# Two-layer hybrid convolution and state-space encoder with dense and expert feed-forward

A Trainium2 kernel in raw Bass, and a series of changes to it. Each change is traced through the code, then its result is given.

Weights stream as numbered units: SP loads unit n into one of six `raw` slots, ACT copies it to a high part in `whi`, DVE subtracts to get the low part in `wlo`, and PE multiplies both parts and adds one to `unit_used`. The semaphores `raw_full`, `hi_ready`, `lo_ready` and `unit_used` order that ring, and each consumer waits for an absolute count. Two mixers run, the first followed by a dense feed-forward loop and the second by a mixture of experts; GpSimd builds the rotation tables used for the state-space part. In the expert loop each of `n_over + E` items gathers tokens through `PM`, runs gate, up and down products, scales the result by `gslot` into `ysc`, and combines it through `PT`. Matmul results sit in the eight banks of `ps`, and per-step semaphores such as `e_pt`, `e_y` and `f_out` order their readers and writers.

## The inputs

The reference program's inputs, by name, type and shape:

~~~text
x: float32 [1, 256, 1024]
norm_mix: float32 [2, 1024]
w_in: float32 [2, 1024, 5632]
b_in: float32 [2, 5632]
conv_w: float32 [2, 3, 1024]
w_conv_out: float32 [2, 1024, 1024]
ssm_a_re: float32 [2, 32, 64]
ssm_a_im: float32 [2, 32, 64]
ssm_log_dt: float32 [2, 32]
ssm_b_re: float32 [2, 32, 64, 16]
ssm_b_im: float32 [2, 32, 64, 16]
ssm_c_re: float32 [2, 32, 16, 64]
ssm_c_im: float32 [2, 32, 16, 64]
ssm_d: float32 [2, 512]
w_glu: float32 [2, 512, 2048]
w_o: float32 [2, 1024, 1024]
norm_ffn: float32 [2, 1024]
dense_w_gate: float32 [1, 1024, 3584]
dense_w_up: float32 [1, 1024, 3584]
dense_w_down: float32 [1, 3584, 1024]
router_w: float32 [1, 1024, 8]
router_b: float32 [1, 8]
moe_w_gate: float32 [1, 8, 1024, 3584]
moe_w_up: float32 [1, 8, 1024, 3584]
moe_w_down: float32 [1, 8, 3584, 1024]
norm_final: float32 [1024]
~~~

## The kernel

This version passes the check below. Parts that the changes do not touch are left out, as marked.

~~~python
import concourse.bass as bass
from concourse import mybir
from contextlib import ExitStack
def hybrid_encoder_kernel(
    nc, x, norm_mix, w_in, b_in, conv_w, w_conv_out, ssm_a_re, ssm_a_im, ssm_log_dt,
    ssm_b_re, ssm_b_im, ssm_c_re, ssm_c_im, ssm_d, w_glu, w_o, norm_ffn,
    dense_w_gate, dense_w_up, dense_w_down, router_w, router_b,
    moe_w_gate, moe_w_up, moe_w_down, norm_final, out,
):
    F32, F32R, I32, U32 = mybir.dt.float32, mybir.dt.float32r, mybir.dt.int32, mybir.dt.uint32
    ALU, ACT, AX = mybir.AluOpType, mybir.ActivationFunctionType, mybir.AxisListType
    P = 128
    T = x.shape[1]
    D = x.shape[2]
    L = w_in.shape[0]
    KC = D // P
    TH = T // P
    F = dense_w_gate.shape[2]
    E = moe_w_gate.shape[1]
    NS = ssm_a_re.shape[2]
    G = ssm_a_re.shape[1]
    CG = ssm_b_re.shape[3]
    DS = G * CG
    NST = G * NS // P
    NU = DS // P
    H = T // 2
    HALF = 2048
    NB = F // 512
    RMS_EPS = 1e-6
    PV_B, PV_CONV, PV_NM, PV_NF, PV_D, PV_AR, PV_AI = 0, 44, 68, 76, 84, 88, 104
    PV_ROWS = 120
    PV_DT = PV_ROWS
    PV_N = PV_ROWS + NST
    KINDS = (["u"] * 2 + ["c", "v"] * 4 + ["b"] * 4 + ["gc"] * 4 + ["gs"] * 4
             + ["o"] * 4 + ["G"] * 2 + ["V"] * 2 + ["w"] * 4)
    NSTEP = len(KINDS)
    INDEX = [KINDS[:s].count(k) for s, k in enumerate(KINDS)]
    AT = {(k, i): s for s, (k, i) in enumerate(zip(KINDS, INDEX))}
    COL0 = {"b": 0, "c": D, "v": 2 * D, "u": 3 * D, "gc": 3 * D + DS, "gs": 4 * D + DS}
    BY_ACT = ("u", "c", "gc", "gs", "G")
    FFN_STEPS = 6 * NB
    BASE = [0, NSTEP + FFN_STEPS]
    MOE0 = 2 * NSTEP + FFN_STEPS
    ITEM = 6 * NB
    RAW, SPL = 6, 3
    BU_AT = [3 + 2 * q for q in range(8)]
    Y_AT = [7 + 2 * q for q in range(8)]
    GELU_AT = [14, 22]
    YSPLIT_AT = 24
    PAIR = [(q, q + 4) if q < 4 else (q + 4, q + 8) for q in range(8)]
    STAT_BANK = [7, 7, 3, 7]
    def bank_of(s):
        return (s % 2) * 2 + (s // 2) % 2
    ctx = ExitStack()
    with ctx:
        def sb(name, shape, dt=F32):
            return ctx.enter_context(nc.sbuf_tensor(name, shape, dt))
        def sem(name):
            return ctx.enter_context(nc.semaphore(name))
# ... lines 60 to 62 left out
        FR = sb("fr", [P, 4 * 2048], F32R)
        used = [0]
        FP = sb("fp", [P, 18192 + 256])
        def take(n):
            used[0] += n
            return FP[:, used[0] - n:used[0]]
        def v3(ap, a):
            return ap.rearrange("p (a n) -> p a n", a=a)
# ... lines 71 to 104 left out
        PM, PT = v3(regZ[:, 1536:1792], TH), regZ[:, 1792:2048]
# ... lines 106 to 116 left out
        KL = L * NST
# ... lines 118 to 122 left out
        rw = sb("rw", [P, KC, E])
        nst = sb("nst", [P, 16])
        moe = sb("moe", [P, 64 + 16 * 8])
        rkI = v3(sb("rki", [P, 2 * 12])[:, :], 2)
        gI = v3(sb("gi", [P, 2 * 12])[:, :], 2)
        meta = sb("meta", [P, 4], I32)
        gcur = sb("gcur", [P, 2])
        gslot = sb("gslot", [P, 1])
        zb = sb("zb", [P, 12])
        ps = ctx.enter_context(nc.psum_tensor("ps", [P, 8, 512], F32))
        raw_full = [sem(f"raw_full{i}") for i in range(RAW)]
        hi_ready, lo_ready, unit_used = sem("hi_ready"), sem("lo_ready"), sem("unit_used")
        x_in, par_in, bc_in, out_done = sem("x_in"), sem("par_in"), sem("bc_in"), sem("out_done")
        late_in, zero_ready = sem("late_in"), sem("zero_ready")
        consts = sem("consts")
        pool_chain, dve_chain, act_chain = sem("pool_chain"), sem("dve_chain"), sem("act_chain")
        ldt_ready = sem("ldt_ready")
        xt_ps, pv_ps, pv_ready, x_copied = sem("xt_ps"), sem("pv_ps"), sem("pv_ready"), sem("x_copied")
        coef_ready, bprep, cprep, bt_ps, ct_ps, bct_ready = (
            sem(n) for n in ("coef_ready", "bprep", "cprep", "bt_ps", "ct_ps", "bct_ready"))
        sq_ready, stat_ps, diag_ready, bc_ps, hf_ready, hh_ready, hl_ready = (
            sem(n) for n in ("sq_ready", "stat_ps", "diag_ready", "bc_ps", "hf_ready", "hh_ready", "hl_ready"))
        free_act, free_dve = sem("free_act"), sem("free_dve")
        gate_ready, ph_ready, pl_ready = sem("gate_ready"), sem("ph_ready"), sem("pl_ready")
        tab_ready, bu_ps, rot_done, z_ready, s_ready, y_ps, yd_done, gin_ready, gact_ready, gelu_done = (
            sem(n) for n in ("tab_ready", "bu_ps", "rot_done", "z_ready", "s_ready", "y_ps", "yd_done",
                             "gin_ready", "gact_ready", "gelu_done"))
# ... lines 150 to 161 left out
        def psum_free(l, s):
            if KINDS[s] in BY_ACT:
                return free_act, l * sum(k in BY_ACT for k in KINDS) + sum(k in BY_ACT for k in KINDS[:s + 1])
            return free_dve, (l * sum(k not in BY_ACT for k in KINDS)
                              + sum(k not in BY_ACT for k in KINDS[:s + 1]))
        def wait_for(eng, pair):
            eng.wait_ge(pair[0], pair[1])
        def half_unit(n0, rounds):
            return n0 if rounds is None else rounds * RAW + n0
        def split_hi(act, n0, rounds=None):
            slot, n = n0 % RAW, half_unit(n0, rounds)
            fills = 16 * (n0 // RAW + 1)
            act.wait_ge(raw_full[slot], fills if rounds is None else rounds * 16 + fills)
            if n0 >= SPL:
                act.wait_ge(unit_used, n - (SPL - 1))
            act.activation(whi[:, slot % SPL, :], raw[:, slot, :], ACT.Copy).then_inc(hi_ready, 1)
        def split_lo(dve, n0, rounds=None):
            slot, n = n0 % RAW, half_unit(n0, rounds)
            dve.wait_ge(hi_ready, n + 1)
            dve.tensor_tensor(wlo[:, slot % SPL, :], raw[:, slot, :],
                              whi[:, slot % SPL, :].bitcast(F32), ALU.subtract).then_inc(lo_ready, 1)
        def load(sp, n0, rounds, src, pattern, k):
            slot, n = n0 % RAW, half_unit(n0, rounds)
            if n0 >= RAW:
                sp.wait_ge(lo_ready, n - (RAW - 1))
            sp.dma_start(raw[:, slot, :].rearrange("p (k n) -> p k n", k=k),
                         src.rearrange(pattern, p=P)).then_inc(raw_full[slot], 16)
        block = ctx.enter_context(nc.Block())
        @block.sync
        def _(sp):
            sp.dma_start(xin, x[0].rearrange("(h p) d -> p h d", p=P)).then_inc(x_in, 16)
            def mixer_loads(l):
                for s, (kind, i) in enumerate(zip(KINDS, INDEX)):
                    n = BASE[l] + s
                    if kind in COL0:
                        c0 = COL0[kind] + 256 * i
                        src, k = w_in[l, :, c0:c0 + 256], 8
                    elif kind == "o":
                        src, k = w_conv_out[l, :, 256 * i:256 * i + 256], 8
                    elif kind == "w":
                        src, k = w_o[l, :, 256 * i:256 * i + 256], 8
                    else:
                        c0 = 512 * i + (D if kind == "G" else 0)
                        src, k = w_glu[l, :, c0:c0 + 512], 4
                    load(sp, n, None, src, "(k p) n -> p k n", k)
            def ffn_load(n, rounds, name, b, i):
                if name == "d":
                    src = dense_w_down[0, bass.ds(b * 512 + i * 256, 256), :]
                    load(sp, n, rounds, src, "(k p) n -> p k n", 2)
                else:
                    w = dense_w_gate if name == "g" else dense_w_up
                    load(sp, n, rounds, w[0, :, bass.ds(b * 512 + i * 256, 256)], "(k p) n -> p k n", 8)
# ... lines 214 to 224 left out
                def ld(n, rounds, name, b, i):
                    if name == "d":
                        src = moe_w_down[0, bass.ds(e, 1), bass.ds(b * 512 + i * 256, 256), :]
                        k = 2
                    else:
                        w = moe_w_gate if name == "g" else moe_w_up
                        src = w[0, bass.ds(e, 1), 512 * i:512 * i + 512, bass.ds(b * 512, 512)]
                        k = 4
                    load(sp, n, rounds, src, "a (k p) n -> p (a k) n", k)
# ... lines 234 to 240 left out
            with sp.Fori(0, E) as e:
                item_loads(e, e)
            sp.wait_ge(r_meta, 1)
            n_over = sp.value_load(meta[0:1, 0:1], min_val=0, max_val=3)
            with sp.If(n_over > 0):
                with sp.Fori(0, n_over) as r:
                    e = sp.value_load(meta[0:1, bass.ds(r + 1, 1)], min_val=0, max_val=E - 1)
                    item_loads(r + E, e)
            for j in range(2):
                slot = (MOE0 + j) % RAW
                sp.wait_ge(lo_ready, n_over * ITEM + (MOE0 + E * ITEM + j - (RAW - 1)))
                sp.dma_start(raw[:, slot, 0:16], w_o[0, 0:P, 0:16]).then_inc(raw_full[slot], 16)
            for h in range(TH):
                sp.wait_ge(fin_ready, h + 1)
                sp.dma_start(out[0, h * P:h * P + P, :], fin[:, h, :]).then_inc(out_done, 16)
            sp.wait_ge(out_done, 16 * TH)
        @block.gpsimd
        def _(pool):
            n_chain = [0]
            def link(ins):
                n_chain[0] += 1
                ins.then_inc(pool_chain, 1)
                pool.wait_ge(pool_chain, n_chain[0])
            link(pool.memset(ident[:, :], 0.0))
            pool.affine_select(out=ident[:, :], in_=ident[:, :], compare_op=ALU.not_equal, fill=1.0,
# ... lines 266 to 273 left out
            def table(l):
# ... lines 275 to 277 left out
                for k in range(7):
# ... lines 279 to 283 left out
                    for t0 in range(0, NST, m):
# ... lines 285 to 295 left out
                        link(pool.tensor_tensor(s1, s1, tmp, ALU.add))
                pool.nop().then_inc(tab_ready, 1)
            pool.wait_ge(coef_ready, 1)
            for l in range(L):
# ... lines 300 to 302 left out
                for q in range(8):
                    m0, m1 = PAIR[q]
                    buf = q % 2
                    C = cosT[:, m0:m1 + 1:4, :].unsqueeze(2).to_broadcast([P, 2, 2, H])
                    S = sinT[:, m0:m1 + 1:4, :].unsqueeze(2).to_broadcast([P, 2, 2, H])
                    def q4(ap):
                        return ap.rearrange("p (a b n) -> p a b n", a=2, b=2)
# ... lines 310 to 322 left out
                if l + 1 < L:
                    pool.wait_ge(y_ps, 8 * (l + 1))
                    for i, (w, c) in enumerate(((ssm_b_re, ssm_c_re), (ssm_b_im, ssm_c_im))):
                        pool.dma_start(braw[i], w[l + 1].rearrange("(m g) n c -> (g n) m c", g=2)).then_inc(late_in, 16)
                        pool.dma_start(craw[i], c[l + 1].rearrange("(j g) c n -> (g c) j n", j=NU)).then_inc(late_in, 16)
            pool.wait_ge(y_ps, 8 * L)
            pool.dma_start(gfin, norm_final.rearrange("(a n) -> a n", a=1).to_broadcast([P, D])).then_inc(late_in, 16)
# ... lines 330 to 332 left out
        def _(act):
            n_chain = [0]
            def link(ins):
                n_chain[0] += 1
                ins.then_inc(act_chain, 1)
                act.wait_ge(act_chain, n_chain[0])
            vst = v3(regU[:, 0:256], 2)
            for l in range(L):
                rows = [(PV_B, b_in[l], 44), (PV_NM, norm_mix[l], KC), (PV_NF, norm_ffn[l], KC), (PV_D, ssm_d[l], NU)]
                for r0, src, k in rows:
                    act.dma_start(vst[r0:r0 + k, l, :], src.rearrange("(r p) -> r p", p=P)).then_inc(par_in, 16)
                act.dma_start(vst[PV_CONV:PV_CONV + 24, l, :],
                              conv_w[l].rearrange("w (r p) -> (w r) p", p=P)).then_inc(par_in, 16)
                for r0, src in ((PV_AR, ssm_a_re), (PV_AI, ssm_a_im)):
                    act.dma_start(vst[r0:r0 + NST, l, :],
                                  src[l].rearrange("(r g) n -> r (g n)", g=2)).then_inc(par_in, 16)
                act.dma_start(ytmp[0:NST, 2 * l:2 * l + 2], ssm_log_dt[l].rearrange("(r g) -> r g", g=2)).then_inc(par_in, 16)
            for i, (w, c) in enumerate(((ssm_b_re, ssm_c_re), (ssm_b_im, ssm_c_im))):
                act.dma_start(braw[i], w[0].rearrange("(m g) n c -> (g n) m c", g=2)).then_inc(bc_in, 16)
                act.dma_start(craw[i], c[0].rearrange("(j g) c n -> (g c) j n", j=NU)).then_inc(bc_in, 16)
            act.dma_start(rw[:, :, :], router_w[0].rearrange("(k p) e -> p k e", p=P)).then_inc(bc_in, 16)
            act.dma_start(moe[:, 0:E], router_b[0:1, :].to_broadcast([P, E])).then_inc(bc_in, 16)
            def norm_squares(v):
                for i in range(4):
                    if v == 0:
                        act.wait_ge(x_copied, i + 1)
                    elif v == 2:
                        act.wait_ge(f_out, i + 1)
                    else:
                        wait_for(act, psum_free(v // 2, AT["w", i]))
                    act.activation(cT[:, 2 * i:2 * i + 2, :], xT[:, 2 * i:2 * i + 2, :], ACT.Square).then_inc(sq_ready, 1)
            def norm_hi(v):
                for i in range(4):
                    act.wait_ge(hf_ready, 4 * v + i + 1)
                    act.activation(hH[:, 2 * i:2 * i + 2, :], hf[:, 2 * i:2 * i + 2, :], ACT.Copy).then_inc(hh_ready, 1)
            def mixer(l):
                base = BASE[l]
                g0 = l * 10
                def early(s):
                    kind, i = KINDS[s], INDEX[s]
                    if kind not in BY_ACT:
                        return
                    b = bank_of(s)
                    if kind == "G":
                        b0 = (s % 2) * 2
                        act.wait_ge(unit_used, base + s + 1)
                        zg = (zr if i == 0 else zi).rearrange("p a n -> p (a n)")
                        ins = act.activation(zg, ps[:, b0:b0 + 2, :].rearrange("p a n -> p (a n)"), ACT.Tanh, scale=0.5)
                        ins.then_inc(free_act, 1)
                        wait_for(act, psum_free(l, s))
                        act.activation(zg, zg, ACT.Copy, scale=0.5, bias=0.5).then_inc(gate_ready, 1)
                        return
                    act.wait_ge(unit_used, base + s + 1)
                    if kind == "gc":
                        wait_for(act, psum_free(l, AT["b", i]))
# ... lines 388 to 401 left out
                    if kind in ("gc", "gs"):
                        wait_for(act, psum_free(l, s))
                        dst = (cT if kind == "gc" else gsT)[:, 2 * i:2 * i + 2, :]
                        act.activation(dst, dst, ACT.Copy, scale=0.5, bias=0.5).then_inc(gate_ready, 1)
                def late(s):
                    kind, i = KINDS[s], INDEX[s]
                    if kind == "b":
                        wait_for(act, psum_free(l, s))
                        act.activation(pH[:, 2 * i:2 * i + 2, :], gsT[:, 2 * i:2 * i + 2, :], ACT.Copy).then_inc(ph_ready, 1)
                    if kind == "V":
                        for j in range(2):
                            act.wait_ge(m_ready, 4 * l + 2 * i + j + 1)
                            t = 4 * i + 2 * j
                            act.activation(pH[:, t:t + 2, :], gsT[:, t:t + 2, :], ACT.Copy).then_inc(mh_ready, 1)
                for s in range(NSTEP + 1):
                    if s > 0:
# ... lines 418 to 422 left out
                    if s in GELU_AT:
                        gi = GELU_AT.index(s)
                        act.wait_ge(gin_ready, 2 * l + gi + 1)
                        link(act.activation(ytmp[:, 0:512], ytmp[:, 0:512], ACT.Tanh, scale=0.7978845608028654))
                        act.activation(ytmp[:, 0:512], ytmp[:, 0:512], ACT.Copy, scale=0.5, bias=0.5).then_inc(gact_ready, 1)
                    if s == YSPLIT_AT:
                        act.wait_ge(gelu_done, 2 * (l + 1))
                        act.wait_ge(unit_used, base + AT["gs", 3] + 1)
                        act.activation(yH, uT, ACT.Copy).then_inc(yh_ready, 1)
            split_hi(act, 0)
            split_hi(act, 1)
# ... lines 434 to 439 left out
            def f_tanh_step(blk, i, n):
                act.wait_ge(unit_used, n + 1)
                act.activation(tgF[:, i, :], ps[:, i, :], ACT.Tanh, scale=0.5).then_inc(f_tanh, 1)
            def f_hi_step(blk, i):
                act.wait_ge(f_hid, blk * 2 + (i + 1))
                act.activation(fH[:, 2 * i:2 * i + 2, :].rearrange("p a n -> p (a n)"), hbF[:, i, :], ACT.Copy).then_inc(f_hi, 1)
            def ffn_slot(blk, r, j):
                n = half_unit(n0 + 4 + j, r)
                if j in (1, 2):
                    f_tanh_step(blk, j - 1, n - 1)
                split_hi(act, n0 + 4 + j + 2, r)
                if j == 0:
                    f_hi_step(blk - 1, 1)
                if j == 5:
                    f_hi_step(blk, 0)
# ... lines 455 to 471 left out
            for b in range(4):
                act.wait_ge(ht_ps, b + 1)
                act.activation(htok[:, b // 2, 512 * (b % 2):512 * (b % 2) + 512], ps[:, b, :], ACT.Copy).then_inc(ht_ready, 1)
            act.wait_ge(r_diff, 1)
            act.activation(moe[:, 8:10], moe[:, 10:12], ACT.Tanh, scale=0.5).then_inc(r_tanh, 1)
            for b in range(4):
                act.wait_ge(xa_ps, b + 1)
                bank = (4, 5, 0, 1)[b]
                act.activation(acc[:, b // 2, 512 * (b % 2):512 * (b % 2) + 512], ps[:, bank, :], ACT.Copy).then_inc(acc_init, 1)
            act.wait_ge(e_xg_ps, 1)
            act.activation(FR[:, 0:1024], ps[:, 5:7, :].rearrange("p a n -> p (a n)"), ACT.Copy).then_inc(e_xgh, 1)
            act.wait_ge(r_meta, 1)
            n_over = act.value_load(meta[0:1, 0:1], min_val=0, max_val=3)
            with act.Fori(0, n_over + E) as item:
                m = item * ITEM + MOE0
                def tanh_step(q, n):
                    act.wait_ge(unit_used, n)
                    act.activation(tgM, ps[:, 0, :], ACT.Tanh, scale=0.5).then_inc(e_tanh, 1)
                def thi_step(q):
                    act.wait_ge(e_t_ps, q + 1)
                    act.activation(FR[:, 2048:2560], ps[:, 2, :], ACT.Copy).then_inc(e_thi, 1)
                for j in range(4):
                    if j == 1:
                        act.wait_ge(e_pt_ps, item + 1)
                        act.activation(PT, ps[:, 7, 0:256], ACT.Copy).then_inc(e_pt, 1)
                        act.activation(gslot[:, :], ps[:, 7, 256:257], ACT.Copy).then_inc(e_pt, 1)
                    if j == 2:
                        tanh_step(item * NB, m + 2)
                    split_hi(act, MOE0 + j + 2, item * NB)
                with act.Fori(0, NB - 1) as r:
                    mm = m + r * 6
                    for j in range(6):
                        if j == 1:
                            thi_step(item * NB + r)
                        if j == 2:
                            tanh_step(item * NB + (r + 1), mm + 6)
                        split_hi(act, MOE0 + j + 6, item * NB + r)
                thi_step(item * NB + (NB - 1))
                act.wait_ge(e_xg_ps, item + 2)
                act.activation(FR[:, 0:1024], ps[:, 5:7, :].rearrange("p a n -> p (a n)"), ACT.Copy).then_inc(e_xgh, 1)
                for j in range(2):
                    split_hi(act, MOE0 + ITEM + j, item * NB)
                act.wait_ge(unit_used, m + ITEM)
                act.wait_ge(e_pt, item * 2 + 2)
                act.activation(ysc, ps[:, 3:5, :].rearrange("p a n -> p (a n)"), ACT.Copy,
                               scale=gslot[:, 0:1]).then_inc(e_y, 1)
            act.wait_ge(e_acc, n_over * 4 + 4 * E)
            for h in range(TH):
                act.activation(fin[:, h, :], acc[:, h, :], ACT.Square, accum_out=nst[:, h:h + 1]).then_inc(fin_sq, 1)
        @block.vector
        def _(dve):
            n_chain = [0]
            def link(ins):
                n_chain[0] += 1
                ins.then_inc(dve_chain, 1)
                dve.wait_ge(dve_chain, n_chain[0])
            def mark(ins):
                n_chain[0] += 1
                ins.then_inc(dve_chain, 1)
                return n_chain[0]
            def tt(o, a, b, op):
                return dve.tensor_tensor(o, a, b, op)
            def stt(o, a, s, b, op0, op1):
                return dve.scalar_tensor_tensor(out=o, in0=a, scalar=s, in1=b, op0=op0, op1=op1)
            def ts(o, a, s1, op0, s2=None, op1=None):
                if op1 is None:
                    return dve.tensor_scalar(o, a, s1, None, op0)
                return dve.tensor_scalar(o, a, s1, s2, op0, op1)
            MUL, ADD, SUB = ALU.mult, ALU.add, ALU.subtract
            def inv_sqrt(y, v, a, b):
                link(ts(a.bitcast(I32), v.bitcast(I32), 1, ALU.logical_shift_right))
                link(ts(y.bitcast(I32), a.bitcast(I32), -1.0, MUL, float(0x5F3759DF), ADD))
                link(ts(b, v, -0.5, MUL))
                for _ in range(3):
                    link(tt(a, y, y, MUL))
                    link(tt(a, a, b, MUL))
                    link(stt(y, a, 1.5, y, ADD, MUL))
            dve.wait_ge(consts, 5)
            dve.wait_ge(par_in, 16 * 8 * L)
            ldx = ytmp[0:NST, 64:64 + L * P].rearrange("p (l g n) -> p (l g) n", l=L, g=2)
            dve.tensor_copy(ldx, ytmp[0:NST, 0:2 * L].unsqueeze(2).to_broadcast([NST, 2 * L, P // 2])).then_inc(ldt_ready, 1)
            for i in range(4):
                dve.wait_ge(xt_ps, i + 1)
                dve.tensor_copy(xT[:, 2 * i:2 * i + 2, :].rearrange("p a n -> p (a n)"), ps[:, i, :]).then_inc(x_copied, 1)
            dve.wait_ge(pv_ps, 1)
            link(dve.tensor_copy(pv[:, :, :], v3(ps[:, 6, 0:L * PV_N], L)))
# ... lines 558 to 565 left out
                def t(n=KL):
                    nxt[0] += n
                    return reg[:, nxt[0] - n:nxt[0]]
                def lay(ap):
                    return ap.rearrange("p (l m) -> p l m", l=L)
# ... lines 571 to 615 left out
                def unit(k):
                    link(tt(a, pwr[:, k, :], pwr[:, k, :], MUL))
                    link(tt(b, pwi[:, k, :], pwi[:, k, :], MUL))
                    link(tt(a, a, b, ADD))
                    link(ts(a, a, -0.5, MUL, 1.5, ADD))
                    link(tt(pwr[:, k, :], pwr[:, k, :], a, MUL))
                    link(tt(pwi[:, k, :], pwi[:, k, :], a, MUL))
# ... lines 623 to 648 left out
            def prepare_bc(l):
# ... lines 650 to 660 left out
                for i in range(2):
                    link(tt(ta, kr, braw[i], MUL))
                    link(tt(tb, ki, braw[1 - i], MUL))
                    for g in range(2):
                        rows = slice(64 * g, 64 * g + 64)
                        link(tt(bd[i][rows, :, CG * g:CG * g + CG], ta[rows], tb[rows], SUB if i == 0 else ADD))
                dve.nop().then_inc(bprep, 1)
                for i in range(2):
                    for g in range(2):
# ... lines 670 to 672 left out
                        else:
                            link(ts(o, craw[i], par[:, g:g + 1], MUL, -1.0, MUL))
                dve.nop().then_inc(cprep, 1)
            def finish_bc(l):
                dve.wait_ge(bt_ps, l + 1)
                link(dve.tensor_copy(BTr.rearrange("p a n -> p (a n)"), ps[:, 4, :]))
                link(dve.tensor_copy(BTi.rearrange("p a n -> p (a n)"), ps[:, 5, :]))
                dve.wait_ge(ct_ps, l + 1)
                link(dve.tensor_copy(CTr.rearrange("p a n -> p (a n)"), ps[:, 6, :]))
                dve.tensor_copy(CTi.rearrange("p a n -> p (a n)"), ps[:, 7, :]).then_inc(bct_ready, 1)
                dve.wait_ge(bct_ready, l + 1)
            def norm(v):
                if v == 2:
                    for i in range(4):
                        dve.wait_ge(unit_used, BASE[1])
                        dve.tensor_copy(xT[:, 2 * i:2 * i + 2, :].rearrange("p a n -> p (a n)"), ps[:, 4 + i, :]).then_inc(f_out, 1)
                dve.wait_ge(stat_ps, v + 1)
                link(ts(nst[:, 0:2], ps[:, STAT_BANK[v], 0:2], 1.0 / D, MUL, RMS_EPS, ADD))
                inv_sqrt(nst[:, 2:4], nst[:, 0:2], nst[:, 4:6], nst[:, 6:8])
                for h in range(TH):
                    ins = ts(tmpD[:, P * h:P * h + P], ident[:, :], nst[:, 2 + h:3 + h], MUL)
                    link(ins)
                dve.nop().then_inc(diag_ready, 1)
                dve.wait_ge(bc_ps, v + 1)
                pg = PV_NM if v % 2 == 0 else PV_NF
                def scaled(i):
                    for c in (2 * i, 2 * i + 1):
                        ins = stt(hf[:, c, :], xT[:, c, :], pv[:, v // 2, pg + c:pg + c + 1], ps[:, STAT_BANK[v], 256:512], MUL, MUL)
                    ins.then_inc(hf_ready, 1)
                def low(i):
                    dve.wait_ge(hh_ready, 4 * v + i + 1)
                    tt(hL[:, 2 * i:2 * i + 2, :], hf[:, 2 * i:2 * i + 2, :],
                       hH[:, 2 * i:2 * i + 2, :].bitcast(F32), SUB).then_inc(hl_ready, 1)
                scaled(0)
                for i in range(1, 4):
                    scaled(i)
                    if v < 3:
                        low(i - 1)
                if v < 3:
                    low(3)
            def rotate(l, q):
                m0, m1 = PAIR[q]
                buf = q % 2
                C = cosT[:, m0:m1 + 1:4, :].unsqueeze(2).to_broadcast([P, 2, 2, H])
                S = sinT[:, m0:m1 + 1:4, :].unsqueeze(2).to_broadcast([P, 2, 2, H])
                def q4(ap):
                    return ap.rearrange("p (a b n) -> p a b n", a=2, b=2)
# ... lines 720 to 756 left out
            def gelu_in(l, gi):
                dve.wait_ge(y_ps, 8 * l + 4 * (gi + 1))
                for a in range(2):
# ... lines 760 to 762 left out
                    link(ins)
                dve.nop().then_inc(yd_done, 1)
                y2 = uT[:, 2 * gi:2 * gi + 2, :].rearrange("p a n -> p (a n)")
                g = ytmp[:, 0:512]
# ... lines 767 to 769 left out
            def gelu_out(l, gi):
                y2 = uT[:, 2 * gi:2 * gi + 2, :].rearrange("p a n -> p (a n)")
                dve.wait_ge(gact_ready, 2 * l + gi + 1)
                tt(y2, y2, ytmp[:, 0:512], MUL).then_inc(gelu_done, 1)
            def mixer(l):
                base = BASE[l]
                def early(s):
                    kind, i = KINDS[s], INDEX[s]
                    b = bank_of(s)
                    if kind == "v":
                        dve.wait_ge(unit_used, base + s + 1)
                        wait_for(dve, psum_free(l, AT["c", i]))
                        for j in range(2):
# ... lines 783 to 800 left out
                    elif kind == "b":
                        dve.wait_ge(unit_used, base + s + 1)
                        for j in range(2):
                            t = 2 * i + j
# ... lines 805 to 875 left out
            def f_silu_step(blk, i):
                dve.wait_ge(f_tanh, blk * 2 + (i + 1))
                stt(sgF[:, i, :], tgF[:, i, :], 1.0, ps[:, i, :], ADD, MUL).then_inc(f_silu, 1)
            def f_hid_step(blk, i, n):
                dve.wait_ge(unit_used, n + 1)
                dve.wait_ge(f_silu, blk * 2 + (i + 1))
                stt(hbF[:, i, :], sgF[:, i, :], 0.5, ps[:, 2 + i, :], MUL, MUL).then_inc(f_hid, 1)
            def f_lo_step(blk, i):
                dve.wait_ge(f_hi, blk * 2 + (i + 1))
                tt(fL[:, 2 * i:2 * i + 2, :].rearrange("p a n -> p (a n)"), hbF[:, i, :],
                   fH[:, 2 * i:2 * i + 2, :].rearrange("p a n -> p (a n)").bitcast(F32), SUB).then_inc(f_lo, 1)
# ... lines 887 to 956 left out
            for j in range(3):
# ... lines 958 to 963 left out
                for h in range(2):
# ... lines 965 to 968 left out
                    link(dve.reduce_sum(gI[:, h, E + j:E + j + 1], moe[:, 152:160], axis=AX.X))
            dve.nop().then_inc(r_meta, 1)
            def select_tokens(item):
                for h in range(2):
                    dve.tensor_scalar(PM[:, h, :], iota[:, :], rkI[:, h, item], None, ALU.is_equal).then_inc(e_sel, 1)
                dve.tensor_copy(gcur[:, :].unsqueeze(2), gI[:, :, item]).then_inc(e_sel, 1)
            def xg_lo(count):
                dve.wait_ge(e_xgh, count)
                tt(FR[:, 1024:2048], ps[:, 5:7, :].rearrange("p a n -> p (a n)"), FR[:, 0:1024].bitcast(F32),
                   SUB).then_inc(e_xgl, 1)
# ... lines 979 to 981 left out
            with dve.Fori(0, n_over + E) as item:
                m = item * ITEM + MOE0
                def silu_step(q):
                    dve.wait_ge(e_tanh, q + 1)
                    stt(sgM, tgM, 1.0, ps[:, 0, :], ADD, MUL).then_inc(e_silu, 1)
                def hid_step(q, n):
                    dve.wait_ge(unit_used, n)
                    dve.wait_ge(e_silu, q + 1)
                    stt(hhM, sgM, 0.5, ps[:, 1, :], MUL, MUL).then_inc(e_hid, 1)
                def tlo_step(q):
                    dve.wait_ge(e_thi, q + 1)
                    tt(FR[:, 2560:3072], ps[:, 2, :], FR[:, 2048:2560].bitcast(F32), SUB).then_inc(e_tlo, 1)
                for j in range(4):
                    if j == 1:
                        dve.wait_ge(e_pt_ps, item + 1)
                        select_tokens(bass.ds(item + 1, 1))
                    if j == 2:
                        silu_step(item * NB)
                    split_lo(dve, MOE0 + j + 2, item * NB)
                with dve.Fori(0, NB - 1) as r:
                    mm = m + r * 6
                    for j in range(6):
                        if j == 0:
                            hid_step(item * NB + r, mm + 4)
                        if j == 1:
                            tlo_step(item * NB + r)
                        if j == 2:
                            silu_step(item * NB + (r + 1))
# ... lines 1010 to 1028 left out
        def _(pe):
            pe.wait_ge(consts, 5)
            pe.wait_ge(x_in, 16)
            for i in range(4):
                for c in (2 * i, 2 * i + 1):
                    for h in range(TH):
                        o = (c % 2) * T + h * P
                        ins = pe.transpose(ps[:, i, o:o + P], xin[:, h, c * P:c * P + P], ident[:, :])
                ins.then_inc(xt_ps, 1)
            pe.wait_ge(ldt_ready, 1)
            vst = v3(regU[:, 0:256], 2)
# ... lines 1040 to 1044 left out
            def three(o, w_h, w_l, x_h, x_l, first, last):
                pe.matmul(o, w_h, x_h, start=first, stop=False, skip_group_check=True)
                pe.matmul(o, w_h, x_l, start=False, stop=False, skip_group_check=True)
                return pe.matmul(o, w_l, x_h, start=False, stop=last, skip_group_check=True)
            def norm(v):
                for i in range(4):
                    pe.wait_ge(sq_ready, 4 * v + i + 1)
                    for c in (2 * i, 2 * i + 1):
                        for h in range(TH):
                            ins = pe.matmul(ps[:, STAT_BANK[v], h:h + 1], cT[:, c, h * P:h * P + P], onesM[:, 0:1],
                                            start=(c == 0 and h == 0), stop=(c == KC - 1), skip_group_check=True)
                ins.then_inc(stat_ps, 1)
                pe.wait_ge(diag_ready, v + 1)
                for h in range(TH):
                    ins = pe.matmul(ps[:, STAT_BANK[v], T + h * P:T + h * P + P], onesM[:, :], tmpD[:, h * P:h * P + P],
                                    start=True, stop=True)
                ins.then_inc(bc_ps, 1)
# ... lines 1062 to 1096 left out
            def mixer(l):
                base = BASE[l]
                for s, (kind, i) in enumerate(zip(KINDS, INDEX)):
                    n = base + s
                    if s == 1:
                        prepare_bc(l)
                    if s in BU_AT:
                        drive_states(l, BU_AT.index(s))
                    if s in Y_AT:
                        read_states(l, Y_AT.index(s))
                    pe.wait_ge(lo_ready, n + 1)
                    if s >= 2:
                        wait_for(pe, psum_free(l, s - 2))
                    slot = n % SPL
                    if kind in ("G", "V"):
                        pe.wait_ge(yl_ready, l + 1)
                        wh, wl = v3(whi[:, slot, :], 4), v3(wlo[:, slot, :], 4)
                        tiles = [(ps[:, (s % 2) * 2 + j // 2, T * (j % 2):T * (j % 2) + T], j) for j in range(4)]
                        kc, xh, xl = 4, yH, yL
                    else:
                        wh, wl = v3(whi[:, slot, :], 8), v3(wlo[:, slot, :], 8)
                        tiles = [(ps[:, bank_of(s), T * j:T * j + T], j) for j in range(2)]
                        kc, (xh, xl) = 8, ((hH, hL) if kind in COL0 else (pH, pL))
                    if kind == "o":
                        pe.wait_ge(pl_ready, 4 * (l + 1))
                    if kind == "w":
                        pe.wait_ge(ml_ready, 4 * (l + 1))
                    for o, j in tiles:
                        for k in range(kc):
                            if s == 0 and j == 0 and k % 2 == 0:
                                pe.wait_ge(hl_ready, 8 * l + k // 2 + 1)
                            cols = slice(P * j, P * j + P)
                            ins = three(o, wh[:, k, cols], wl[:, k, cols], xh[:, k, :], xl[:, k, :], k == 0, k == kc - 1)
                    ins.then_inc(unit_used, 1)
            norm(0)
            mixer(0)
            norm(1)
            n0 = NSTEP
            def up_or_gate(n, slot, bank, first_use=False):
                wh, wl = v3(whi[:, slot % SPL, :], 8), v3(wlo[:, slot % SPL, :], 8)
                pe.wait_ge(lo_ready, n + 1)
                for j in range(2):
                    for k in range(8):
# ... lines 1140 to 1142 left out
                        ins = three(ps[:, bank, T * j:T * j + T], wh[:, k, cols], wl[:, k, cols],
                                    hH[:, k, :], hL[:, k, :], k == 0, k == 7)
                ins.then_inc(unit_used, 1)
            def down(n, slot, blk, i, last=False):
                wh, wl = v3(whi[:, slot % SPL, :], 2), v3(wlo[:, slot % SPL, :], 2)
                pe.wait_ge(lo_ready, n + 1)
                pe.wait_ge(f_lo, blk * 2 + (i + 1))
                for j in range(KC):
                    for k in range(2):
                        cols = slice(P * j, P * j + P)
                        ins = three(ps[:, 4 + j // 2, T * (j % 2):T * (j % 2) + T], wh[:, k, cols], wl[:, k, cols],
                                    fH[:, 2 * i + k, :], fL[:, 2 * i + k, :], False, last and k == 1)
                ins.then_inc(unit_used, 1)
            for j, (name, i) in enumerate(HEAD_STEPS):
                n = n0 + j
# ... lines 1158 to 1164 left out
                    slot = (n0 + 4 + j) % RAW
                    if name == "g":
                        pe.wait_ge(f_silu, r * 2 + (i + 1))
                        up_or_gate(n, slot, i)
                    elif name == "u":
                        pe.wait_ge(f_hid, r * 2 + (i + 1))
                        up_or_gate(n, slot, 2 + i)
                    else:
                        down(n, slot, r, i)
            for i in range(2):
                down(n0 + ITEM - 2 + i, (n0 + ITEM - 2 + i) % RAW, NB - 1, i, last=(i == 1))
            norm(2)
            pe.wait_ge(f_out, 4)
            mixer(1)
            norm(3)
            pe.wait_ge(hf_ready, 16)
            pe.wait_ge(bc_in, 16 * 6)
            for h in range(TH):
                for c in range(KC):
                    ins = pe.matmul(ps[:, 7, E * h:E * h + E], hf[:, c, h * P:h * P + P], rw[:, c, :],
                                    start=(c == 0), stop=(c == KC - 1))
            ins.then_inc(r_logit, 1)
            wait_for(pe, psum_free(1, NSTEP - 1))
            for h in range(TH):
                for c in range(KC):
# ... lines 1190 to 1207 left out
            def gather(count):
                pe.wait_ge(e_sel, count * 3)
                for c in range(KC):
                    for h in range(TH):
                        ins = pe.matmul(ps[:, 5 + c // 4, P * (c % 4):P * (c % 4) + P], htok[:, h, c * P:c * P + P],
                                        PM[:, h, :], start=(h == 0), stop=(h == TH - 1))
                ins.then_inc(e_xg_ps, 1)
# ... lines 1215 to 1218 left out
            n_over = pe.value_load(meta[0:1, 0:1], min_val=0, max_val=3)
            def expert_product(n, slot, bank, i):
                wh, wl = v3(whi[:, slot % SPL, :], 4), v3(wlo[:, slot % SPL, :], 4)
                pe.wait_ge(lo_ready, n + 1)
                for k in range(4):
                    o, c = ps[:, bank, :], 4 * i + k
                    pe.matmul(o, xgH[:, c, :], wh[:, k, :], start=(c == 0), stop=False, skip_group_check=True)
                    pe.matmul(o, xgH[:, c, :], wl[:, k, :], start=False, stop=False, skip_group_check=True)
                    ins = pe.matmul(o, xgL[:, c, :], wh[:, k, :], start=False, stop=(c == KC - 1), skip_group_check=True)
                ins.then_inc(unit_used, 1)
            def expert_down(n, slot, q, i, last=False):
                wh, wl = v3(whi[:, slot % SPL, :], 2), v3(wlo[:, slot % SPL, :], 2)
                pe.wait_ge(lo_ready, n + 1)
                pe.wait_ge(e_tlo, q + 1)
                for k in range(2):
                    for j in range(2):
# ... lines 1235 to 1237 left out
                        ins = pe.matmul(o, tL[:, c, :], wh[:, k, cols], start=False, stop=last and c == 3, skip_group_check=True)
                ins.then_inc(unit_used, 1)
            def turn_hidden(q):
                pe.wait_ge(e_hid, q + 1)
                for c in range(4):
                    ins = pe.transpose(ps[:, 2, P * c:P * c + P], hhM[:, P * c:P * c + P], ident[:, :])
                ins.then_inc(e_t_ps, 1)
            with pe.Fori(0, n_over + E) as item:
# ... lines 1246 to 1283 left out
                pe.wait_ge(e_y, item + 1)
                pe.wait_ge(e_pt, item * 2 + 2)
                pe.wait_ge(e_xgl, item + 2)
                for k, bank in enumerate(COMB_BANKS):
                    pe.matmul(ps[:, bank, :], PT[:, P * (k // 2):P * (k // 2) + P], ysc[:, 512 * (k % 2):512 * (k % 2) + 512],
                              start=True, stop=True).then_inc(e_comb, 1)
HEAD_STEPS = [("g", 0), ("g", 1), ("u", 0), ("u", 1)]
LOOP_STEPS = [("g", 0), ("g", 1), ("d", 0), ("d", 1), ("u", 0), ("u", 1)]
COMB_BANKS = (5, 6, 7, 2)
_INS = ["x", "norm_mix", "w_in", "b_in", "conv_w", "w_conv_out", "ssm_a_re", "ssm_a_im", "ssm_log_dt",
# ... lines 1294 to 1296 left out
def kernel(**inputs):
# ... lines 1298 to 1303 left out
    for name in _INS:
        a = _np.ascontiguousarray(inputs[name])
        arrays[f"in_{name}"] = a
        args.append(nc.dram_tensor(f"in_{name}", a.shape, _mybir.dt.from_np(a.dtype), kind="ExternalInput").ap())
    shape = inputs["x"].shape
    args.append(nc.dram_tensor("out_0", shape, _mybir.dt.float32, kind="ExternalOutput").ap())
# ... lines 1310 to 1313 left out
~~~

## The check

Each version is built for the chip and then run in the instruction-level simulator with its race detector on. The run must end, and the outputs must be finite and agree with the reference within bounds. A version can fail by a data race (a PSUM bank conflict among them), a semaphore race, a deadlock, NaN or inf, wrong values, a read of memory that it has not written, or a refusal by the build. The simulator fills memory that was never written with NaN and refuses most reads of bytes that still belong to an earlier tile.

## Change 1, to the kernel above

~~~diff
--- before.py
+++ after.py
@@ -512,7 +512,6 @@
                 for j in range(2):
                     split_hi(act, MOE0 + ITEM + j, item * NB)
                 act.wait_ge(unit_used, m + ITEM)
-                act.wait_ge(e_pt, item * 2 + 2)
                 act.activation(ysc, ps[:, 3:5, :].rearrange("p a n -> p (a n)"), ACT.Copy,
                                scale=gslot[:, 0:1]).then_inc(e_y, 1)
             act.wait_ge(e_acc, n_over * 4 + 4 * E)
~~~

The change removes the ACT wait on `e_pt` that stood before the activation writing `ysc` with `gslot` as its scale. Two things are to be checked: whether the write of `gslot` is complete before that activation reads it under the waits that remain, and whether the wait on `e_pt` left in PE still orders `PT` before the matmuls that read it with `ysc`.

In each item ACT writes `gslot` in the `j == 1` branch, just ahead of `split_hi(act, MOE0 + j + 2, item * NB)`, which there handles unit m + 3 and raises `hi_ready` to m + 4. On DVE `split_lo` awaits that m + 4 before it raises `lo_ready`, and PE's `expert_product` and `expert_down` await `lo_ready` at n + 1 before `unit_used` counts unit n.

`act.wait_ge(unit_used, m + ITEM)` asks for every unit through m + ITEM - 1, and ITEM is 6 * NB, so unit m + 3 is among them. The Trainium skill (PSUM — Partial Sum Buffer) states that the ScalarE queue is strict FIFO and that an increment attached to an engine instruction fires on completion. The wait that remains therefore runs through ACT, DVE and PE from an activation behind the `gslot` copy, and the scale is read after it is written.

`e_pt` gains one from ACT's `PT` copy and one from its `gslot` copy, two per item. `pe.wait_ge(e_pt, item * 2 + 2)` thus covers both of this item, and `pe.wait_ge(e_y, item + 1)` covers `ysc`, ahead of the matmuls that read `PT` and `ysc`.

Verdict: it passes the check.

Result: the version passed the check.

## Change 2, on top of change 1

~~~diff
--- before.py
+++ after.py
@@ -250,6 +250,7 @@
                 slot = (MOE0 + j) % RAW
                 sp.wait_ge(lo_ready, n_over * ITEM + (MOE0 + E * ITEM + j - (RAW - 1)))
                 sp.dma_start(raw[:, slot, 0:16], w_o[0, 0:P, 0:16]).then_inc(raw_full[slot], 16)
+                sp.wait_ge(raw_full[slot], n_over * (16 * NB) + 16 * ((MOE0 + E * ITEM + j) // RAW + 1))
             for h in range(TH):
                 sp.wait_ge(fin_ready, h + 1)
                 sp.dma_start(out[0, h * P:h * P + P, :], fin[:, h, :]).then_inc(out_done, 16)
@@ -355,12 +356,17 @@
             def norm_squares(v):
                 for i in range(4):
                     if v == 0:
-                        act.wait_ge(x_copied, i + 1)
+                        act.wait_ge(xt_ps, i + 1)
+                        src = ps[:, i, :]
                     elif v == 2:
-                        act.wait_ge(f_out, i + 1)
+                        act.wait_ge(unit_used, BASE[1])
+                        src = ps[:, 4 + i, :]
                     else:
                         wait_for(act, psum_free(v // 2, AT["w", i]))
-                    act.activation(cT[:, 2 * i:2 * i + 2, :], xT[:, 2 * i:2 * i + 2, :], ACT.Square).then_inc(sq_ready, 1)
+                        src = xT[:, 2 * i:2 * i + 2, :]
+                    act.activation(cT[:, 2 * i:2 * i + 2, :].rearrange("p a n -> p (a n)"),
+                                   src if v % 2 == 0 else src.rearrange("p a n -> p (a n)"),
+                                   ACT.Square).then_inc(sq_ready, 1)
             def norm_hi(v):
                 for i in range(4):
                     act.wait_ge(hf_ready, 4 * v + i + 1)
@@ -494,7 +500,6 @@
                     if j == 1:
                         act.wait_ge(e_pt_ps, item + 1)
                         act.activation(PT, ps[:, 7, 0:256], ACT.Copy).then_inc(e_pt, 1)
-                        act.activation(gslot[:, :], ps[:, 7, 256:257], ACT.Copy).then_inc(e_pt, 1)
                     if j == 2:
                         tanh_step(item * NB, m + 2)
                     split_hi(act, MOE0 + j + 2, item * NB)
@@ -684,7 +689,8 @@
                 if v == 2:
                     for i in range(4):
                         dve.wait_ge(unit_used, BASE[1])
-                        dve.tensor_copy(xT[:, 2 * i:2 * i + 2, :].rearrange("p a n -> p (a n)"), ps[:, 4 + i, :]).then_inc(f_out, 1)
+                        link(dve.tensor_copy(xT[:, 2 * i:2 * i + 2, :].rearrange("p a n -> p (a n)"), ps[:, 4 + i, :]))
+                    dve.nop().then_inc(f_out, 1)
                 dve.wait_ge(stat_ps, v + 1)
                 link(ts(nst[:, 0:2], ps[:, STAT_BANK[v], 0:2], 1.0 / D, MUL, RMS_EPS, ADD))
                 inv_sqrt(nst[:, 2:4], nst[:, 0:2], nst[:, 4:6], nst[:, 6:8])
@@ -993,6 +999,7 @@
                 for j in range(4):
                     if j == 1:
                         dve.wait_ge(e_pt_ps, item + 1)
+                        dve.tensor_copy(gslot[:, :], ps[:, 7, 256:257]).then_inc(e_pt, 1)
                         select_tokens(bass.ds(item + 1, 1))
                     if j == 2:
                         silu_step(item * NB)
@@ -1173,7 +1180,7 @@
             for i in range(2):
                 down(n0 + ITEM - 2 + i, (n0 + ITEM - 2 + i) % RAW, NB - 1, i, last=(i == 1))
             norm(2)
-            pe.wait_ge(f_out, 4)
+            pe.wait_ge(f_out, 1)
             mixer(1)
             norm(3)
             pe.wait_ge(hf_ready, 16)
~~~

The change moves the `gslot` copy to DVE, lets `norm_squares` read PSUM for two norms, signals `f_out` once, and adds SP waits on `raw_full`. Two things are to be checked: whether each DVE write of `gslot` is ordered against the ACT reads for `ysc` on either side, and whether accesses to `xT` and those PSUM banks stay ordered without ACT's waits on `x_copied` and `f_out`.

DVE's `gslot` copy at `j == 1` precedes its `split_lo` of unit m + 3, and ACT's `act.wait_ge(unit_used, m + ITEM)` includes that unit, so the copy is done before `ysc` is computed. The next item's copy follows DVE's `split_lo` of unit m + ITEM + 2, whose `hi_ready` ACT raises only after `ysc`. The writes and reads of `gslot` are ordered on both sides.

In `norm_squares(0)` ACT now reads `src = ps[:, i, :]` behind `act.wait_ge(xt_ps, i + 1)`. DVE copies the same `ps[:, i, :]` into `xT` behind `dve.wait_ge(xt_ps, i + 1)`; its earlier waits are `consts` and `par_in`. For i = 0 one PE increment opens both, and each reads all 512 columns of bank 0 on 128 partitions. The removed wait on `x_copied` was what put ACT's square after DVE's copy. The Trainium skill (PSUM — Partial Sum Buffer) counts two engines reading one bank and quadrant at once as a collision.

`v == 2` repeats this on banks 4 to 7, and the moved `gslot` copy shares bank 7 with ACT's `PT` copy. Both come after norm 0, so bank 0 is met first.

Verdict: it fails with a data race.

Result: the version failed with a data race.

~~~text
PsumBankConflict: PSUM bank conflict (core 0): DVE READ(ps) and the earlier Activation READ(ps) both use PSUM bank 0, partitions 0-31, and nothing orders them: the earlier instruction is Activation instruction #25 and engine DVE is only synchronized with Activation instructions through #0. Two engines may not access one 2048-byte PSUM bank within the same 32-partition quadrant at the same time, reads included and whether or not their bytes overlap (here partitions 0-127 on Activation and 0-127 on DVE): the bank is one single-ported RAM per partition and the hardware does not arbitrate. On trn2 the NEFF runs to completion and NRT reports TRAINIUM_NC_ERROR_TYPE_PSUM_COLLISION (NRT_EXEC_COMPLETED_WITH_ERR, code 1004), a colliding read can return corrupted data and a colliding Activation or DVE write is mostly dropped; measured for every pairing of a PE write, an Activation read or write and a DVE read or write in one block, clean across quadrants and across banks. Order the two with a semaphore wait, or put them on different banks. (neuron-cc's scheduler fences such pairs, in a pass concourse does not run; Tile serializes the accesses to each PSUM bank.)
[cut]
~~~

## Change 3, to the kernel above

~~~diff
--- before.py
+++ after.py
@@ -250,6 +250,7 @@
                 slot = (MOE0 + j) % RAW
                 sp.wait_ge(lo_ready, n_over * ITEM + (MOE0 + E * ITEM + j - (RAW - 1)))
                 sp.dma_start(raw[:, slot, 0:16], w_o[0, 0:P, 0:16]).then_inc(raw_full[slot], 16)
+                sp.wait_ge(raw_full[slot], n_over * (16 * NB) + 16 * ((MOE0 + E * ITEM + j) // RAW + 1))
             for h in range(TH):
                 sp.wait_ge(fin_ready, h + 1)
                 sp.dma_start(out[0, h * P:h * P + P, :], fin[:, h, :]).then_inc(out_done, 16)
~~~

The change makes SP wait on `raw_full[slot]` after each of the two closing loads into `raw`, before it goes on to the output stores. Two things are to be checked: whether the awaited value equals what `raw_full[slot]` holds once that load lands, for every `n_over`, and whether that load can complete without anything SP does after the new wait.

Every load of unit n goes to slot n % 6 and adds 16 to that slot's `raw_full`. The closing loads are units N = MOE0 + (E + n_over) * ITEM + j, and ITEM is 6 * NB, so their slot is (MOE0 + j) % 6; MOE0 is 68 + 6 * NB, which gives slots 2 and 3. Unit N is fill N // 6 + 1 of its slot, and 16 times that is n_over * 16 * NB + 16 * ((MOE0 + E * ITEM + j) // 6 + 1), the awaited value for every `n_over`. ACT's `split_hi(act, MOE0 + ITEM + j, item * NB)` in the last item, n_over + E - 1, awaits the same number on the same semaphore.

Before each load SP waits on `lo_ready` at N - 5, that is through unit N - 6, which is m + ITEM - 6 + j of the last item and is split ahead of the closing units. Once issued, the transfer runs on DMA engines that wait on no semaphore, so it lands and adds its 16 unaided. After the first new wait SP has the second load with its own waits, which the first load does not need, the stores behind `fin_ready` and the wait on `out_done`. No circle forms.

Verdict: it passes the check.

Result: the version passed the check.
